# A change to a kernel

A Trainium2 kernel in Tile. Each change is traced through the code before it is run; then its result is given, and at the end why.

## The inputs

From the reference program:

~~~python
D_MODEL = 2048
BATCH = 1
SEQ = 512
DEPTH = 1
DEC_BATCH = 8
DEC_SEQ = 1
PAST_LEN = 4096
PAGE_SIZE = 128
HEAD_DIM = 64
D_MIX = D_MODEL
D_ATTN = D_MIX // 2
D_CONV = D_MIX - D_ATTN
N_HEADS = D_ATTN // HEAD_DIM
CONV_GROUPS = D_CONV // HEAD_DIM
CONV_WIDTH = 3
D_FF = 4 * D_MODEL
DILATED_CONFIGS = ((128, 1), (512, 4), (2048, 16))
ATTN_WINDOW = max(w for w, _ in DILATED_CONFIGS)
N_BUCKETS = 32
MAX_DISTANCE = 2048
Q_BLOCK = 128
EPS = 1e-6
ATTN_SCALE = HEAD_DIM ** -0.5
D_IN = 3 * D_ATTN + 3 * D_CONV
kernel_name = "hymba_dilated_swa_shortconv_decoder_step"
_drawn_inputs = setup_inputs
def setup_inputs(seed: int = 0) -> dict:
    key = jax.random.key(seed)
    ks = jax.random.split(key, 17)
    wb = min(ATTN_WINDOW, PAST_LEN)
    f32 = jnp.float32
    def nrm(k, shape, scale=1.0):
        return jax.random.normal(k, shape, f32) * scale
    return {
        "x_prompt": nrm(ks[0], (BATCH, SEQ, D_MODEL)),
        "x_sample": nrm(ks[1], (DEC_BATCH, DEC_SEQ, D_MODEL)),
        "state_attn_k": nrm(ks[2], (DEPTH, DEC_BATCH, wb, N_HEADS, HEAD_DIM)),
        "state_attn_v": nrm(ks[3], (DEPTH, DEC_BATCH, wb, N_HEADS, HEAD_DIM)),
        "state_conv": nrm(ks[4], (DEPTH, DEC_BATCH, CONV_WIDTH - 1, D_CONV)),
        "rel_bias": nrm(ks[5], (N_BUCKETS, N_HEADS), 0.5),
        "norm_mix": 1.0 + nrm(ks[6], (DEPTH, D_MODEL), 0.05),
        "w_in": nrm(ks[7], (DEPTH, D_MODEL, D_IN), D_MODEL ** -0.5),
        "q_norm": 1.0 + nrm(ks[8], (DEPTH, HEAD_DIM), 0.05),
        "k_norm": 1.0 + nrm(ks[9], (DEPTH, HEAD_DIM), 0.05),
        "conv_w": nrm(ks[10], (DEPTH, CONV_WIDTH, D_CONV), CONV_WIDTH ** -0.5),
        "attn_out_norm": 1.0 + nrm(ks[11], (DEPTH, D_ATTN), 0.05),
        "conv_out_norm": 1.0 + nrm(ks[12], (DEPTH, D_CONV), 0.05),
        "w_out": nrm(ks[13], (DEPTH, D_MIX, D_MODEL), D_MIX ** -0.5),
        "norm_mlp": 1.0 + nrm(ks[14], (DEPTH, D_MODEL), 0.05),
        "w_up": nrm(ks[15], (DEPTH, D_MODEL, D_FF), D_MODEL ** -0.5),
        "w_down": nrm(ks[16], (DEPTH, D_FF, D_MODEL), 0.8 * D_FF ** -0.5),
    }
def setup_inputs(seed=0):
    import zlib
    import numpy as np
    out = dict(_drawn_inputs(seed))
    spreads = {}
    factors = {}
    for name, (base, spread) in spreads.items():
        noise = np.random.default_rng([zlib.crc32(name.encode()), seed]).standard_normal(out[name].shape)
        drawn = base * np.exp(spread * noise) if base else spread * noise
        out[name] = __import__('jax').numpy.asarray(drawn.astype(out[name].dtype))
    for name, factor in factors.items():
        out[name] = (out[name] * factor).astype(out[name].dtype)
    return out
~~~

## The kernel

This version passes the check below. Parts that the changes do not touch are left out, as marked.

~~~python
import math
from collections import deque
from functools import partial
from itertools import chain
from contextlib import ExitStack
import numpy as np
import concourse.bass as bass
import concourse.tile as tile
from concourse import mybir
from concourse._compat import with_exitstack
import concourse._compat as _compat
def _warn_once_fixed(msg, *args, **kwargs):
    kwargs.pop("level", None)
    pass
_compat.warn_once_per_call_stack = _warn_once_fixed
_compat.log.warn_once_per_call_stack = _warn_once_fixed
try:
    import concourse.bass as _b
    _b.log.warn_once_per_call_stack = _warn_once_fixed
except Exception:
    pass
F32 = mybir.dt.float32
F32R = mybir.dt.float32r
AF = mybir.ActivationFunctionType
OP = mybir.AluOpType
AX = mybir.AxisListType
D = 2048
SEQ = 512
NB = 8
TOK = SEQ + NB
HT = TOK // 2
H = 16
E = 64
DA = H * E
FF = 8192
WB = 2048
KT = D // 128
EPS = 1e-6
NEG = -1e30
N_BUCKETS = 32
CONFIGS = ((128, 1), (512, 4), (2048, 16))
LN_EXP_SET = 6
# ... lines 43 to 45 left out
GROUPS = ((1920, 1, 128), (1536, 4, 96), (0, 16, 96))
NP = (128, 97, 96)
GOFF = (0, 128, 225)
NKEY = 321
def _buckets(dist):
    n_exact = N_BUCKETS // 2
    dist = np.asarray(dist)
    large = n_exact + (np.log(np.maximum(dist, 1) / n_exact) / np.log(2048 / n_exact)
                       * (N_BUCKETS - n_exact)).astype(np.int32)
    large = np.minimum(large, N_BUCKETS - 1)
    return np.where(dist < n_exact, dist, large).astype(np.int32)
def _count(d):
    return sum(1 for w, s in CONFIGS if d >= 0 and d <= w and d % s == 0)
def _dist_constants(dists):
    oh = np.zeros((N_BUCKETS, len(dists)), np.float32)
    lc = np.full((len(dists),), NEG, np.float32)
    bk = _buckets(np.maximum(dists, 0))
    for i, d in enumerate(dists):
        n = _count(d)
        if n:
            oh[bk[i], i] = 1.0
            lc[i] = math.log(n)
    return oh, lc
@with_exitstack
def hymba_kernel(ctx, tc, xT, wi, wo, wu, wd, state_k, state_v, sconv, relb, relrep, ohp, lcp, ohd, lcd,
                 gains, qkg, convw, yT, okT, ovT, ocp, oks, ovs, ocs):
    nc = tc.nc
    V, S, P, T, SP = nc.vector, nc.scalar, nc.gpsimd, nc.tensor, nc.sync
    cst = ctx.enter_context(tc.tile_pool(name="cst", bufs=1))
    sl = ctx.enter_context(tc.tile_pool(name="sl", bufs=3))
    wk = ctx.enter_context(tc.tile_pool(name="wk", bufs=1))
    dr = ctx.enter_context(tc.tile_pool(name="dr", bufs=1, space=bass.MemoryType.DRAM))
    p1 = ctx.enter_context(tc.tile_pool(name="p1", bufs=2, space=bass.MemoryType.PSUM))
    p2_scope = ExitStack()
    p2 = p2_scope.enter_context(tc.tile_pool(name="p2", bufs=2, space=bass.MemoryType.PSUM))
    ctx.enter_context(tc.manual_schedule())
    S.add_instruction(mybir.InstLoadActFuncSet(name=nc.get_next_instruction_name(),
                                               act_func_set_id=LN_EXP_SET, ins=[], outs=[]))
    def wt(shape=(128, 2, HT), name="w"):
        return wk.tile(list(shape), F32, name=name, tag="w", bufs=16)
    def gt(shape, name="g"):
        return wk.tile(list(shape), F32, name=name, tag="g", bufs=4)
    def flat(t):
        return t.rearrange("p a b -> p (a b)")
    R0 = cst.tile([128, 2, 8, 2, HT], F32R, name="R0")
    R1 = cst.tile([128, 2, 8, 2, HT], F32R, name="R1")
    R2 = cst.tile([128, 2, 8, 2, HT], F32R, name="R2", tag="R2")
    R3 = cst.tile([128, 8, 2, HT], F32, name="R3", tag="R3")
    R0f, R1f, R2f = (r.rearrange("p a b c d -> p (a b c d)") for r in (R0, R1, R2))
    stream = []
    stream += [wi[0, 0], wi[8, 0], wi[0, 1], wi[8, 1]]
# ... lines 97 to 100 left out
    NS = len(stream)
    raws, his, los = {}, {}, {}
    pos = [0]
    LA = 2
    CL = (WB - 1) * DA // 16
    CC = CL // 23
    copies = [(src, dst, b, i) for b in range(NB) for src, dst in ((state_k, oks), (state_v, ovs)) for i in range(23)]
    copies = deque(copies)
    def copy_chunk():
        if copies:
            src, dst, b, i = copies.popleft()
            a = bass.AP(tensor=src.tensor, offset=src.offset + (b * WB + 1) * DA + i * CC, ap=[[CL, 16], [1, CC]])
            o = bass.AP(tensor=dst.tensor, offset=dst.offset + b * WB * DA + i * CC, ap=[[CL, 16], [1, CC]])
            SP.dma_start(o, a)
    def load(i):
        if i < NS and i not in raws:
            raws[i] = sl.tile([128, 8, 128], F32, name="raw", bufs=3)
            SP.dma_start(raws[i], stream[i])
    def split_part(i, h):
        S.activation(his[i][:, h], raws[i][:, h], AF.Copy)
        V.tensor_tensor(los[i][:, h], raws[i][:, h], his[i][:, h].bitcast(F32), OP.subtract)
    def split(i):
        if i < NS and i not in his:
            load(i)
            his[i] = sl.tile([128, 8, 128], F32R, name="whi")
            los[i] = sl.tile([128, 8, 128], F32R, name="wlo")
            split_part(i, slice(0, 8))
            del raws[i]
    def next_half():
        i = pos[0]
        pos[0] += 1
        split(i)
        split(i + 1)
        load(i + LA + 1)
        if i >= 12 and not 46 <= i < 96:
            copy_chunk()
            if i % 5 == 0:
                copy_chunk()
        return his.pop(i), los.pop(i)
    bg, bgn = deque(), deque()
    done = {"scores": 0}
    def advance(q):
        while q:
            try:
                next(q[0])
                return
            except StopIteration:
                q.popleft()
    def step():
        for e in bgn:
            e[0] -= 1
        if bgn and bgn[0][0] < 0 and done["scores"] >= bgn[0][1]:
            try:
                next(bgn[0][2])
            except StopIteration:
                bgn.popleft()
        advance(bg)
    def drain():
        while bg or bgn:
            step()
    def wait(n):
        for _ in range(n):
            yield
    def mm():
        return p1.tile([128, 2, 512], F32, name="mm", bufs=2)
    def wtile():
        return p2.tile([128, 512], F32, name="pw", bufs=3)
    def stile():
        return p2.tile([128, 512], F32, name="pS", bufs=1)
    def block(ps, wh, wl, k, xh, xl, start, stop, bgs=True):
        for n, (a, b) in enumerate(((wh, xh), (wh, xl), (wl, xh))):
            for t in range(2):
                T.matmul(ps[t][:, :HT] if isinstance(ps, tuple) else ps[:, t, :HT], a[:, k, :], b[:, t, :],
                         start=start and n == 0, stop=stop and n == 2)
                if bgs and (n, t) in ((1, 0), (2, 1)):
                    step()
        if bgs and k == 3:
            split(pos[0] + 1)
    g_all = cst.tile([128, 3, KT], F32, name="g_all")
    S.dma_start(g_all, gains)
    xt = {}
    def load_x(k):
        xt[k] = wt(name="xt")
        SP.dma_start(xt[k], xT[:, k])
    load_x(0)
    for i in range(2):
        raws[i] = sl.tile([128, 8, 128], F32, name="raw", bufs=3)
    for h in range(2):
        for i in range(2):
            SP.dma_start(raws[i][:, 4 * h:4 * h + 4], stream[i][:, 4 * h:4 * h + 4])
        load_x(1 + 2 * h)
        load_x(2 + 2 * h)
    load_x(5)
    load(2)
    load_x(6)
    load_x(7)
    qkgt = cst.tile([128, 2], F32, name="qkgt")
    relt = cst.tile([32, H], F32, name="relt")
    cwt = cst.tile([128, 3, 8], F32, name="cwt")
    sct = cst.tile([128, 8, 2, NB], F32, name="sct")
    ident = cst.tile([128, 128], F32, name="ident")
    P.memset(ident, 1.0)
    P.affine_select(ident, ident, pattern=[[-1, 128]], compare_op=OP.is_equal, fill=0.0, base=0,
                    channel_multiplier=1)
    bd = cst.tile([128, 128], F32R, name="bd")
    V.memset(bd.bitcast(F32), 0.0)
    V.memset(bd[0:64, 0:64].bitcast(F32), 1.0 / E)
    V.memset(bd[64:128, 64:128].bitcast(F32), 1.0 / E)
    ones_d = cst.tile([128, 128], F32, name="ones_d")
    V.memset(ones_d, 1.0 / D)
    ones_a = cst.tile([128, 128], F32, name="ones_a")
    V.memset(ones_a, 1.0 / DA)
    sel = cst.tile([128, 256], F32R, name="sel")
    V.memset(sel.bitcast(F32), 0.0)
    V.memset(sel[:, 127:128].bitcast(F32), 1.0)
    epst = cst.tile([128, 1], F32, name="epst")
    V.memset(epst, EPS)
    def rsqrt(out, st, tmp):
        S.activation(tmp, st, AF.Ln, bias=epst)
        S.activation(tmp, tmp, AF.Exp, scale=-0.5)
        V.scalar_tensor_tensor(out, st, EPS, tmp, op0=OP.add, op1=OP.mult)
        V.scalar_tensor_tensor(out, out, -0.5, tmp, op0=OP.mult, op1=OP.mult)
        V.scalar_tensor_tensor(out, out, 1.5, tmp, op0=OP.add, op1=OP.mult)
    def rstd_gen(out, accs, ones, lead=0):
        yield from wait(lead)
        for t in range(2):
            st = wtile()
            for i, acc in enumerate(accs):
                T.matmul(st[:, :HT], ones, acc[:, t, :], start=i == 0, stop=i == len(accs) - 1)
            tmp = wk.tile([128, HT], F32, name="h", bufs=4)
            rsqrt(out[:, t, :], st[:, :HT], tmp)
            yield
    def split_act(hi, lo, src, g):
        S.activation(hi, src, AF.Copy, scale=g)
        V.scalar_tensor_tensor(lo, src, g, hi.bitcast(F32), op0=OP.mult, op1=OP.subtract)
    def xg(k):
        r = R0 if k < 8 else R1
        return r[:, 0, k % 8], r[:, 1, k % 8]
    accs = [wt(name="acc") for _ in range(2)]
    ps0 = [mm(), mm()]
    def x_tile(k):
        if k + 8 < KT:
            load_x(k + 8)
        x = xt.pop(k)
        hi, lo = xg(k)
        split_act(hi, lo, x, g_all[:, 0, k:k + 1])
        acc = accs[k % 2]
        sq = acc if k < 2 else wt(name="sq")
        if k < 2:
            P.tensor_tensor(sq, x, x, OP.mult)
        else:
            S.activation(sq, x, AF.Square)
            V.tensor_tensor(acc, acc, sq, OP.add)
    rstd = wt(name="rstd")
    for i in range(2):
        his[i] = sl.tile([128, 8, 128], F32R, name="whi")
        los[i] = sl.tile([128, 8, 128], F32R, name="wlo")
    his[3], los[3] = (R2f[:, i * 1024:(i + 1) * 1024].rearrange("p (k n) -> p k n", k=8) for i in range(2))
    x_tile(0)
    for i in range(2):
        split_part(i, slice(0, 4))
    x_tile(1)
    for k in range(KT):
        if k + 2 < KT:
            x_tile(k + 2)
        if k == 0:
            for i in range(2):
                split_part(i, slice(4, 8))
                del raws[i]
            load(3)
        elif k == 3:
            split(2)
            load(4)
            for t_, src in ((qkgt, qkg), (relt, relb), (cwt, convw), (sct, sconv)):
                SP.dma_start(t_, src)
        elif k == 5:
            split_part(3, slice(0, 8))
            del raws[3]
            load(5)
        elif k == 9:
            split(4)
        if k == 15:
            for _ in rstd_gen(rstd, accs, ones_d):
                pass
        hi, lo = xg(k)
        for i in range(2):
            wi_ = i + (2 if k >= 8 else 0)
            block(ps0[i], his[wi_], los[wi_], k % 8, hi, lo, k == 0, k == KT - 1, bgs=False)
    for i in range(4):
        del his[i], los[i]
    pos[0] = 4
    V.tensor_scalar(qkgt[:, 0:1], qkgt[:, 0:1], E ** -0.5, None, op0=OP.mult)
    scr_rr = dr.tile([H, 640], F32, name="scr_rr")
    scr_T = dr.tile([128, 8, 2, 512], F32, name="scr_T")
    scr_qkv = dr.tile([NB, 3, DA], F32, name="scr_qkv")
    in_scr = set()
    def toeplitz(j):
        in_scr.add(j)
        SP.dma_start(scr_T[:, j].rearrange("p h c -> h p c"),
                     bass.AP(tensor=scr_rr.tensor, offset=scr_rr.offset + 2 * j * 640 + 127,
                             ap=[[640, 2], [-1, 128], [1, 512]]))
    def load_T(j):
        assert j in in_scr
        TB[j] = gt([128, 2, 512], name="T")
        SP.dma_start(TB[j], scr_T[:, j])
    def bias_gen():
        oh = gt([32, 640], name="oh")
        SP.dma_start(oh, ohp)
        lc = gt([H, 640], name="lc")
        SP.dma_start(lc, lcp)
        yield
        rr = gt([H, 640], name="rr")
        for t in range(2):
            st = wtile()
            T.matmul(st[:H, :320], relt, oh[:, t * 320:(t + 1) * 320], start=True, stop=True)
            V.tensor_tensor(rr[:, t * 320:(t + 1) * 320], st[:H, :320], lc[:, t * 320:(t + 1) * 320], OP.add)
            yield
        SP.dma_start(scr_rr, rr)
        yield from wait(8)
        toeplitz(0)
        toeplitz(1)
    bg.append(bias_gen())
    qh, ql, kh, kl = (R2f[:, i * TOK:(i + 1) * TOK] for i in range(4))
    pth = R2f[:, 2080:2080 + 2048].rearrange("p (s t) -> p s t", s=4)
    ptl = R2f[:, 4128:4128 + 2048].rearrange("p (s t) -> p s t", s=4)
    vh = R2f[:, 6176:6176 + 512].rearrange("p (s f) -> p s f", s=4)
    vl = R2f[:, 6688:6688 + 512].rearrange("p (s f) -> p s f", s=4)
    RAW, TB = {}, {}
    def norm_gen(j, raw, sq, gain, hi, lo, k_out):
        for t in range(2):
            st = wtile()
            for i in range(2):
                T.matmul(st[:, :HT], bd, sq[i][:, t, :], start=i == 0, stop=i == 1)
            yield from wait(3)
            r0 = wk.tile([128, HT], F32, name="h", bufs=4)
            S.activation(r0, st[:, :HT], AF.Ln, bias=epst)
            S.activation(r0, r0, AF.Exp, scale=-0.5)
            t1 = wk.tile([128, HT], F32, name="h", bufs=4)
            V.scalar_tensor_tensor(t1, st[:, :HT], EPS, r0, op0=OP.add, op1=OP.mult)
            V.scalar_tensor_tensor(raw[:, t, :], raw[:, t, :], gain, r0, op0=OP.mult, op1=OP.mult)
            V.scalar_tensor_tensor(t1, t1, -0.5, r0, op0=OP.mult, op1=OP.mult)
            V.scalar_tensor_tensor(raw[:, t, :], t1, 1.5, raw[:, t, :], op0=OP.add, op1=OP.mult)
            yield from wait(3)
        S.activation(hi, flat(raw), AF.Copy)
        V.tensor_tensor(lo, flat(raw), hi.bitcast(F32), OP.subtract)
        if k_out is not None:
            SP.dma_start(k_out, flat(raw)[:, :SEQ])
        done["norm", j] = done.get(("norm", j), 0) + 1
    def attn_gen(j):
        while done.get(("norm", j)) != 2:
            yield
        if j not in TB:
            load_T(j)
        yield from wait(1 if j else 10)
        st = wtile()
        for i in range(3):
            T.transpose(st[:NB, i * 128:(i + 1) * 128], flat(RAW[i, j])[:, SEQ:], ident)
        yield from wait(3)
        stg = wt((NB, 3, 128), name="stg")
        S.activation(stg.rearrange("p a b -> p (a b)"), st[:NB, :384], AF.Copy)
        SP.dma_start(scr_qkv[:, :, j * 128:(j + 1) * 128], stg)
        st = wtile()
        for s in range(4):
            T.transpose(st[:, s * 128:(s + 1) * 128], flat(RAW[2, j])[:, s * 128:(s + 1) * 128], ident)
        yield from wait(3)
        sv = st.rearrange("p (s f) -> p s f", s=4)
        S.activation(vh, sv, AF.Copy)
        V.tensor_tensor(vl, sv, vh.bitcast(F32), OP.subtract)
        yield
        pt = {}
        def score(hp, tb):
            w = (tb + 1) * 128
            r = slice(hp * E, (hp + 1) * E)
            q = slice(tb * 128, (tb + 1) * 128)
            s = stile()
            for n, (a, b) in enumerate(((qh, kh), (qh, kl), (ql, kh))):
                T.matmul(s[:, :w], a[r, q], b[r, :w], start=n == 0, stop=n == 2)
            lg = wt((128, 512), name="lg")
            sm = wk.tile([128, 4], F32, name="sm", bufs=8)
            V.tensor_tensor_reduce(out=lg[:, :w], in0=s[:, :w], in1=TB[j][:, hp, 512 - w:], scale=1.0, scalar=-3e38,
                                   op0=OP.add, op1=OP.max, accum_out=sm[:, 0:1])
            V.tensor_scalar(sm[:, 1:2], sm[:, 0:1], -1.0, None, op0=OP.mult)
            S.activation(lg[:, :w], lg[:, :w], AF.Exp, bias=sm[:, 1:2], accum_out=sm[:, 2:3])
            pt[hp, tb] = lg, sm
        def norm_p(hp, tb):
            w = (tb + 1) * 128
            lg, sm = pt[hp, tb]
            V.reciprocal(sm[:, 3:4], sm[:, 2:3])
            V.tensor_scalar(lg[:, :w], lg[:, :w], sm[:, 3:4], None, op0=OP.mult)
        def trans(hp, tb):
            lg, sm = pt.pop((hp, tb))
            st = wtile()
            for s in range(tb + 1):
                T.transpose(st[:, s * 128:(s + 1) * 128], lg[:, s * 128:(s + 1) * 128], ident)
            sv = st.rearrange("p (s t) -> p s t", s=4)[:, :tb + 1]
            q = slice(tb * 128, (tb + 1) * 128)
            S.activation(pth[:, :tb + 1, q], sv, AF.Copy)
            V.tensor_tensor(ptl[:, :tb + 1, q], sv, pth[:, :tb + 1, q].bitcast(F32), OP.subtract)
        def pv(hp):
            st = wtile()
            for s in range(4):
                for n, (a, b) in enumerate(((vh, pth), (vh, ptl), (vl, pth))):
                    T.matmul(st[:, s * 128:], a[:, s, :], b[:, s, s * 128:], start=s == 0 and n == 0,
                             stop=s == 3 and n == 2, skip_group_check=True)
                yield
            r = slice(hp * E, (hp + 1) * E)
            S.activation(flat(R3[:, j])[r, :SEQ], st[r, :], AF.Copy)
            yield
        seq = [(hp, tb) for hp in range(2) for tb in range(4)]
        for n in range(len(seq) + 3):
            if n < len(seq):
                score(*seq[n])
            if 1 <= n <= len(seq):
                norm_p(*seq[n - 1])
            if n == len(seq) - 1:
                done["scores"] = j + 1
            yield from wait(3)
            if n == 7:
                yield from wait(3)
                if j < 6:
                    toeplitz(j + 2)
                yield from pv(0)
            if n >= 3:
                trans(*seq[n - 3])
            yield from wait(3)
        yield from wait(5)
        yield from pv(1)
    def ev_qkv(t, j, ps):
        raw = wt(name="raw")
        RAW[t, j] = raw
        if isinstance(ps, tuple):
            for h in range(2):
                V.tensor_tensor(raw[:, h], ps[h][:, :HT], rstd[:, h], OP.mult)
        else:
            V.tensor_tensor(raw, ps[:, :, :HT], rstd, OP.mult)
        if t == 1 and j:
            load_T(j)
        if t < 2:
            sh, sl_ = (wk.tile([128, 2, HT], F32R, name="sq", tag=g_, bufs=n_) for g_, n_ in (("w", 16), ("g", 4)))
            S.activation(sh, raw, AF.Square)
            sq = wt(name="tmp")
            P.tensor_tensor(sq, raw, raw, OP.mult)
            P.tensor_tensor(sl_, sq, sh.bitcast(F32), OP.subtract)
            hi, lo = (qh, ql) if t == 0 else (kh, kl)
            bgn.append([24 if j else 30, j, norm_gen(j, raw, (sh, sl_), qkgt[:, t:t + 1], hi, lo, okT[:, j] if t else None)])
        else:
            SP.dma_start(ovT[:, j], flat(raw)[:, :SEQ])
            bg.append(attn_gen(j))
    def proj(ev, ps=None):
        ps = ps or mm()
        for h in range(2):
            wh, wl = next_half()
            for k in range(8):
                hi, lo = xg(8 * h + k)
                block(ps, wh, wl, k, hi, lo, h == 0 and k == 0, h == 1 and k == 7)
        ev(ps)
    ev_qkv(0, 0, ps0[0])
    ev_qkv(1, 0, ps0[1])
    for j in range(8):
        for t in range(3):
            if j or t == 2:
                proj(lambda ps: ev_qkv(t, j, ps), None if j else (stile(), wtile()))
    def dec_gen():
        yield from wait(20)
        new_k, new_v = scr_qkv[:, 1], scr_qkv[:, 2]
        for src, dst in ((new_k, oks), (new_v, ovs)):
            SP.dma_start(bass.AP(tensor=dst.tensor, offset=dst.offset + (WB - 1) * DA, ap=[[WB * DA, NB], [1, DA]]), src)
        tiles = {}
        def load_q(b):
            for i in range(2):
                tiles["q", b, i] = wt((128, 8, E), name="qb")
                SP.dma_start(tiles["q", b, i].rearrange("p h e -> p (h e)"),
                             bass.AP(tensor=scr_qkv.tensor, offset=scr_qkv.offset + b * 3 * DA + i * 512,
                                     ap=[[0, 128], [1, 512]]))
        def load_kv(src, new, kind, b, g):
            r0, dr_, n = GROUPS[g]
            t = gt([128, H, E], name="kv")
            tiles[kind, b, g] = t
            f = t.rearrange("p h e -> p (h e)")
            SP.dma_start(f[:n], bass.AP(tensor=src.tensor, offset=src.offset + (b * WB + r0) * DA,
                                        ap=[[dr_ * DA, n], [1, DA]]))
            if g == 1:
                SP.dma_start(f[96:97], new[b:b + 1])
        sc = wt((128, 3, 128), name="sc")
        items = [(b, g) for b in range(NB) for g in range(3)]
        def pre(n):
            if n < len(items):
                b, g = items[n]
                if g == 0:
                    load_q(b)
                load_kv(state_k, new_k, "k", b, g)
        pre(0)
        pre(1)
        yield from wait(12)
        for n in range(len(items) + 1):
            if n < len(items):
                b, g = items[n]
                t = tiles["k", b, g]
# ... lines 499 to 502 left out
            if n:
                b, g = items[n - 1]
                t = tiles.pop(("k", b, g))
                V.tensor_reduce(sc[:NP[g], g, b * H:(b + 1) * H], t[:NP[g]], axis=AX.X, op=OP.add)
            pre(n + 2)
            yield from wait(3)
        yield from wait(6)
        st = wtile()
        for g in range(3):
            T.transpose(st[:, GOFF[g]:GOFF[g] + NP[g]], sc[:NP[g], g, :], ident[:NP[g], :NP[g]])
        oh = gt([32, NKEY], name="oh")
        SP.dma_start(oh, ohd)
        lc = wt((128, NKEY), name="lc")
        SP.dma_start(lc, lcd)
        rp = wt((32, 128), name="rp")
        SP.dma_start(rp, relrep)
        yield from wait(12)
        sb = stile()
        T.matmul(sb[:, :NKEY], rp, oh, start=True, stop=True)
        yield from wait(2)
        V.tensor_tensor(lc, sb[:, :NKEY], lc, OP.add)
        sm = wk.tile([128, 4], F32, name="sm", bufs=8)
        lg = wt((128, NKEY), name="lg")
        V.tensor_tensor_reduce(out=lg, in0=st[:, :NKEY], in1=lc, scale=1.0, scalar=-3e38,
                               op0=OP.add, op1=OP.max, accum_out=sm[:, 0:1])
        V.tensor_scalar(sm[:, 1:2], sm[:, 0:1], -1.0, None, op0=OP.mult)
        S.activation(lg, lg, AF.Exp, bias=sm[:, 1:2], accum_out=sm[:, 2:3])
        yield from wait(2)
        yield from wait(2)
        V.reciprocal(sm[:, 3:4], sm[:, 2:3])
        V.tensor_scalar(lg, lg, sm[:, 3:4], None, op0=OP.mult)
        yield from wait(2)
        yield from wait(2)
        st = wtile()
        for g in range(3):
            T.transpose(st[:NP[g], g * 128:(g + 1) * 128], lg[:, GOFF[g]:GOFF[g] + NP[g]], ident)
        pT = wt((128, 3, 128), name="pT")
        yield from wait(2)
        for g in range(3):
            S.activation(pT[:NP[g], g, :], st[:NP[g], g * 128:(g + 1) * 128], AF.Copy)
        loaded = set()
        def prev(n):
            if n < len(items) and n not in loaded:
                loaded.add(n)
                load_kv(state_v, new_v, "v", *items[n])
        od = [wtile(), wtile()]
        prev(0)
        prev(1)
        yield from wait(12)
        for n in range(len(items) + 1):
            if n < len(items):
                b, g = items[n]
                t = tiles["v", b, g]
# ... lines 556 to 558 left out
            if n and items[n - 1][1]:
                b, g = items[n - 1]
                a = tiles["v", b, 0]
                V.tensor_tensor(a[:NP[g]], a[:NP[g]], tiles.pop(("v", b, g))[:NP[g]], OP.add)
                if g == 2:
                    a = tiles.pop(("v", b, 0)).rearrange("p h e -> p (h e)")
                    parts = []
                    for i in range(2):
                        ah, al = (wk.tile([128, 512], F32R, name="ah", tag="w", bufs=16) for _ in range(2))
                        S.activation(ah, a[:, i * 512:(i + 1) * 512], AF.Copy)
                        V.tensor_tensor(al, a[:, i * 512:(i + 1) * 512], ah.bitcast(F32), OP.subtract)
                        parts += [ah, al]
                    prev(n + 2)
                    yield from wait(13)
                    for m, t in enumerate(parts):
                        T.matmul(od[m // 2], sel[:, 127 - b:255 - b], t, start=b == 0 and m % 2 == 0,
                                 stop=b == NB - 1 and m % 2 == 1)
            prev(n + 2)
            yield from wait(3)
        os = [wt((NB, 512), name="os") for _ in range(2)]
        for i in range(2):
            S.activation(os[i], od[i][:NB], AF.Copy)
        yield from wait(4)
        st = wtile()
        for f in range(8):
            T.transpose(st[:, f * NB:(f + 1) * NB], os[f // 4][:, f % 4 * 128:f % 4 * 128 + 128], ident[:NB, :NB])
        yield from wait(2)
        S.activation(R3.rearrange("p k a b -> p k (a b)")[:, :, SEQ:],
                     st[:, :64].rearrange("p (f b) -> p f b", f=8), AF.Copy)
    cp_o = cst.tile([128, 8, 2], F32, name="cp_o")
    cs_o = cst.tile([128, 8, 2, NB], F32, name="cs_o")
    CV = {}
    def ev_conv(t, j, ps):
        if t == 0:
            CV["v"] = wt(name="vc")
            V.tensor_tensor(CV["v"], ps[:, :, :HT], rstd, OP.mult)
        elif t == 1:
            gc = wt(name="gc")
            V.tensor_tensor(gc, ps[:, :, :HT], rstd, OP.mult)
            up = wt((128, TOK + 2), name="up")
            P.memset(up[:, 0:2], 0.0)
            V.tensor_tensor(up[:, 2:], flat(gc), flat(CV.pop("v")), OP.mult)
            y = wt(name="y")
            yf = flat(y)
            V.tensor_scalar(yf, up[:, 2:], cwt[:, 2, j:j + 1], None, op0=OP.mult)
            for i in (1, 0):
                V.scalar_tensor_tensor(yf[:, :SEQ], up[:, i:i + SEQ], cwt[:, i, j:j + 1], yf[:, :SEQ],
                                       op0=OP.mult, op1=OP.add)
                V.scalar_tensor_tensor(yf[:, SEQ:], sct[:, j, i, :], cwt[:, i, j:j + 1], yf[:, SEQ:],
                                       op0=OP.mult, op1=OP.add)
            P.tensor_copy(cp_o[:, j, :], up[:, SEQ:SEQ + 2])
            P.tensor_copy(cs_o[:, j, 0, :], sct[:, j, 1, :])
            P.tensor_copy(cs_o[:, j, 1, :], up[:, SEQ + 2:])
            CV["y"] = y
        else:
# ... lines 614 to 620 left out
            else:
                sq = wt(name="sq")
                S.activation(sq, c, AF.Square)
                V.tensor_tensor(CV["acc"], CV["acc"], sq, OP.add)
    bg.append(dec_gen())
    for j in range(8):
        for t in range(3):
# ... lines 628 to 630 left out
    S.dma_start(ocs, cs_o)
    X1 = {k: (gt([128, 2, 2, HT], name="x1") if k % 2 == 0 else None) for k in range(8)}
    def x1(k):
        return X1[k - k % 2][:, k % 2] if k < 8 else R3[:, k - 8]
    rstd_c = wt(name="rstd_c")
    rstd_a = wt(name="rstd_a")
    def o_gen():
        acc = wt(name="acc_a")
        for k in range(8):
            sq = wt(name="sq") if k else acc
            S.activation(sq, R3[:, k], AF.Square)
            if k:
                V.tensor_tensor(acc, acc, sq, OP.add)
            yield from wait(4)
        yield from rstd_gen(rstd_a, [acc], ones_a, 8)
        for k in range(8):
            V.tensor_tensor(R3[:, k], R3[:, k], rstd_a, OP.mult)
            split_act(R0[:, 0, k], R0[:, 1, k], R3[:, k], g_all[:, 1, k:k + 1])
            yield from wait(14)
    bg.append(rstd_gen(rstd_c, [CV["acc"]], ones_a, 11))
    bg.append(o_gen())
    for o in range(16):
        xr = wt(name="xr")
# ... lines 654 to 660 left out
        if o == 15:
            drain()
        V.tensor_tensor(x1(o), tmp, xr, OP.add)
    OPS = ("B11", "T1", "T2", "B21", "T3", "B22", "T4")
    scr_x1 = dr.tile([128, KT, 2, HT], F32, name="scr_x1")
    scr_a = dr.tile([128, 8, 7, 4, HT], F32, name="scr_a")
    def slot(flat_ap, n, kts):
        size = 2 * kts * HT
        v = flat_ap[:, n * size:(n + 1) * size].rearrange("p (h k n) -> p h k n", h=2, k=kts)
        return v[:, 0], v[:, 1]
    def split2(hi, lo, src, eng=V):
        S.activation(hi, src, AF.Copy)
        eng.tensor_tensor(lo, src, hi.bitcast(F32), OP.subtract)
    XO = {"B11": slot(R1f, 0, 8), "T1": slot(R1f, 1, 8), "T2": slot(R2f, 0, 8), "B21": slot(R2f, 1, 8),
# ... lines 675 to 682 left out
    NG = len(groups)
    Q = {}
    def q_load(gi, o, h):
        if gi >= NG:
            return
        src = groups[gi][3][o, h]
        if o == 0:
            t = sl.tile([128, 8, 128], F32, name="raw", bufs=3)
# ... lines 691 to 700 left out
    def pieces(*qs):
        if any(isinstance(q, list) for q in qs):
            for i in range(2):
                yield tuple(q[i] if isinstance(q, list) else q[:, 4 * i:4 * i + 4] for q in qs)
        else:
            yield qs
    def on_vector(gi, i):
        if gi < 31:
            return gi >= 4
        return i in {31: (1, 3), 32: (3,)}.get(gi, (1, 2, 3, 4))
    def q_sum(gi, i):
        out, a, b, op = SUMS[i]
        if gi < NG:
            e = V if on_vector(gi, i) else P
            for o_, a_, b_ in pieces(Q[gi, *out], Q[gi, *a], Q[gi, *b]):
                e.tensor_tensor(o_, a_, b_, op)
    SUMS = {1: ((1, 0), (1, 0), (1, 1), OP.add),
# ... lines 718 to 720 left out
    AQ = ((0, 0), (1, 0), (0, 0), (0, 1), (1, 0), (0, 0), (1, 1))
    WHL = {}
    def q_split_gen(n, halves=False):
# ... lines 724 to 726 left out
        hi = sl.tile([128, 8, 128], F32R, name="whi")
        lo = sl.tile([128, 8, 128], F32R, name="wlo")
# ... lines 729 to 740 left out
    def q_split(n):
        next(q_split_gen(n), None)
# ... lines 743 to 760 left out
    def pair_a(i):
        xa = x1(i)
        V.tensor_tensor(xa[:, 1], xa[:, 1], xa[:, 0], OP.subtract)
        yield
        split2(XO["B11"][0][:, i], XO["B11"][1][:, i], xa[:, 0])
        yield
        split2(XO["T1"][0][:, i], XO["T1"][1][:, i], xa[:, 1])
        yield
    def pair_b(i):
        xa, xb = x1(i), x1(i + 8)
        V.tensor_tensor(xa[:, 1], xb[:, 1], xa[:, 1], OP.subtract)
        yield
        split2(XO["T2"][0][:, i], XO["T2"][1][:, i], xa[:, 1])
        yield
        split2(XO["B21"][0][:, i], XO["B21"][1][:, i], xb[:, 0])
        V.tensor_tensor(xa[:, 0], xa[:, 1], xa[:, 0], OP.subtract)
        V.tensor_tensor(xa[:, 1], xb[:, 0], xa[:, 1], OP.subtract)
        yield
    def square_gen(n, x1t):
        sq = wt(name="sq") if n else acc2
        S.activation(sq, x1t, AF.Square)
        if n:
            P.tensor_tensor(acc2, acc2, sq, OP.add)
        yield
    def out_done(n, o, ps):
        late = q_split_gen(2, True) if n == 15 else iter(())
# ... lines 787 to 790 left out
        S.activation(x1(o), x1t, AF.Copy, scale=g_all[:, 2, o:o + 1])
        next(late, None)
        bg.append(chain(wait(2), pair_b(o - 8) if n % 2 else pair_a(o)))
        if n >= 14:
            drain()
        if n == 15:
            bg.append(late_gen())
            bg.append(chain(wait(24), square_gen(n, x1t)))
        else:
            next(square_gen(n, x1t), None)
# ... lines 801 to 820 left out
    p3 = ctx.enter_context(tc.tile_pool(name="p3", bufs=2, space=bass.MemoryType.PSUM))
    def late_gen():
# ... lines 823 to 829 left out
        t4 = cst.tile([128, 2, 8, HT], F32R, name="T4x", tag="R3")
# ... lines 831 to 836 left out
    RA = {}
    KEPT = ("B11", "B21", "T3", "B22")
    def a_load(c, names=OPS):
        RA.setdefault(c, {})
        if c and "B11" in names:
            t = cst.tile([128, 4, 4, HT], F32, name="ra", tag="R3")
            RA[c].update({name: [(0, 4, t[:, i])] for i, name in enumerate(KEPT)})
        for name in names:
            if name not in RA[c]:
                RA[c][name] = [(k, k + 2, wt((128, 2, HT), name="ra")) for k in (0, 2)]
            for k0, k1, v in RA[c][name]:
                SP.dma_start(v, scr_a[:, c, OPS.index(name), k0:k1])
    def put(c, name, src):
        s_ = free_slots.popleft()
        DO[c, name] = s_
        for k0, k1, v in src:
            if isinstance(s_, list):
                for i in range(2):
                    v_ = v if k1 - k0 == 2 else v[:, 2 * i:2 * i + 2]
                    if k0 <= 2 * i < k1:
                        split2(s_[0][i], s_[1][i], v_)
            else:
                split2(s_[0][:, k0:k1], s_[1][:, k0:k1], v)
    def op_gen(c):
        for i, name in enumerate(OPS):
            put(c, name, RA[c].pop(name))
            if c == 0:
                a_load(c, OPS[i + 3:i + 4])
            yield
    def op_view(s_):
        if isinstance(s_, list):
            return tuple((lambda kt, h=h: s_[h][kt // 2][:, kt % 2, :]) for h in range(2))
        return tuple((lambda kt, h=h: s_[h][:, kt, :]) for h in range(2))
    def product(n, ps, x, kts):
        wh, wl = WHL.pop(n)
        for k in range(8):
            r, kt = divmod(k, kts)
            for m, (a, b) in enumerate(((wh, x[0]), (wh, x[1]), (wl, x[0]))):
                T.matmul(ps[:, r, :HT], a[:, k, :], b(kt),
                         start=n % 7 in ((0, 1, 3) if kts == 8 else (0, 1)) and kt == 0 and m == 0,
                         stop=kt == kts - 1 and m == 2, skip_group_check=True)
                if m:
                    step()
    FIRST = 3
    rstd2, rstd2sq = wt(name="rstd2"), wt(name="rstd2sq")
    relu, todo, A12 = deque(), deque(), {}
    def out_a(k, names, src):
        i = [OPS.index(name) for name in names]
        SP.dma_start(scr_a[:, k // 8, i[0]:i[-1] + 1:max(1, i[-1] - i[0]), k % 4], src)
    def square_out(t, k, n, late=False):
        if late:
            V.tensor_tensor(t, t, rstd2sq, OP.mult)
# ... lines 889 to 903 left out
    def sum_t1(a, k):
        V.tensor_tensor(a[:, 0], a[:, 1], a[:, 0], OP.subtract)
        out_a(k, ("T1",), a[:, 0:1])
    def sum_t2(t2, a, b):
        V.tensor_tensor(t2[:, 0], b[:, 1], a[:, 0], OP.subtract)
    def sum_t3(a, b, k):
        V.tensor_tensor(a[:, 1], b[:, 1], a[:, 1], OP.subtract)
        out_a(k, ("T3",), a[:, 1:2])
    def sum_t4(t2, b, k):
        V.tensor_tensor(t2[:, 1], b[:, 0], t2[:, 0], OP.subtract)
        out_a(k, ("T2", "T4"), t2)
# ... lines 915 to 917 left out
    ACCT = (3, 10, 17, 24)
    LOADS = ((0, 3), (0, 6), (1, 2), (1, 5), (2, 1), (2, 4), (3, 0))
    for n in range(7 * NG):
        gi, pi = divmod(n, 7)
        kind, c, g, _ = groups[gi]
        if pi == 0:
            pa, pb = (p1, p3) if gi % 2 == 0 else (p3, p1)
            nm = {p1: "mm", p3: "mn"}
            A_ = pa.tile([128, 2, 512], F32, name=nm[pa], bufs=2)
            if kind == "up":
                cs = [wt(name="cs") for _ in range(2)]
        elif pi == 1:
            D_ = pb.tile([128, 2, 512], F32, name=nm[pb], bufs=2)
        elif pi == 3 and kind == "up":
            C_ = pa.tile([128, 2, 512], F32, name=nm[pa], bufs=2)
# ... lines 933 to 937 left out
        if kind == "up":
# ... lines 939 to 966 left out
            if gi == 2 and pi == 4:
                st = p3.tile([128, 2, 512], F32, name="mn", bufs=2)
                for t in range(2):
                    T.matmul(st[:, t, :HT], ones_d, acc2[:, t, :], start=True, stop=True)
                for t in range(2):
                    rsqrt(rstd2[:, t], st[:, t, :HT], wk.tile([128, HT], F32, name="h", bufs=4))
                V.tensor_tensor(rstd2sq, rstd2, rstd2, OP.mult)
        else:
# ... lines 975 to 977 left out
            if pi == 0:
                C_ = pa.tile([128, 2, 512], F32, name=nm[pa], bufs=2)
# ... lines 980 to 991 left out
        if n == 31 * 7 + 3:
            acc = cst.tile([128, KT, 2, HT], F32, name="yacc", tag="R2")
# ... lines 994 to 996 left out
        for _ in range(2):
# ... lines 998 to 1007 left out
        elif kind == "down":
            if g == 3:
                free_slots.append(DO.pop((c, OPS[pi])))
            if c == 0 and (g, pi) in ((0, 0), (1, 0)):
                free_slots.append([[wk.tile([128, 2, HT], F32R, name="wo", tag="w", bufs=16)
# ... lines 1013 to 1026 left out
def kernel(x_prompt, x_sample, state_attn_k, state_attn_v, state_conv, rel_bias,
# ... lines 1028 to 1033 left out
    A = lambda a: np.asarray(a)
    C = np.ascontiguousarray
    def cols(v):
        return A(v).reshape(-1, 128).T
# ... lines 1038 to 1041 left out
    ins = {
# ... lines 1043 to 1051 left out
        "relrep": np.tile(rel, (1, NB)),
        "ohp": oh_p,
        "lcp": np.tile(lc_p, (H, 1)),
        "ohd": oh_d,
        "lcd": np.tile(lc_d, (128, 1)),
        "gains": np.stack([cols(norm_mix), np.concatenate([cols(attn_out_norm), cols(conv_out_norm)], 1),
                           cols(norm_mlp)], 1),
        "qkg": np.stack([np.tile(A(q_norm).reshape(E), 2), np.tile(A(k_norm).reshape(E), 2)], 1),
# ... lines 1060 to 1072 left out
    for name, a in ins.items():
        a = C(a)
        arrays[name] = a
        args.append(nc.dram_tensor(name, a.shape, _mybir.dt.from_np(a.dtype), kind="ExternalInput").ap())
    for name, shape in outs.items():
        args.append(nc.dram_tensor(name, shape, _mybir.dt.float32, kind="ExternalOutput").ap())
# ... lines 1079 to 1088 left out
~~~

## The check

Each version is built for the chip and then run in the instruction-level simulator with its race detector on. The run must end, and the outputs must be finite and agree with the reference within bounds. A version can fail by a data race, a semaphore race, a deadlock, NaN or inf, wrong values, a read of memory that it has not written, or a refusal by the build. The simulator fills memory that was never written with NaN and refuses most reads of bytes that still belong to an earlier tile. Tile gives a tile its slot at its first write; tiles of one tag take their slots in the order in which the code first writes them, while other ready work may be reordered; a deadlock over slots is found when the kernel is built.

## Change 1, to the kernel above

~~~diff
--- before.py
+++ after.py
@@ -164,9 +164,9 @@
     def mm():
         return p1.tile([128, 2, 512], F32, name="mm", bufs=2)
     def wtile():
-        return p2.tile([128, 512], F32, name="pw", bufs=3)
+        return p2.tile([128, 512], F32, name="pw", bufs=2)
     def stile():
-        return p2.tile([128, 512], F32, name="pS", bufs=1)
+        return p2.tile([128, 512], F32, name="pS", bufs=2)
     def block(ps, wh, wl, k, xh, xl, start, stop, bgs=True):
         for n, (a, b) in enumerate(((wh, xh), (wh, xl), (wl, xh))):
             for t in range(2):
@@ -182,6 +182,12 @@
     def load_x(k):
         xt[k] = wt(name="xt")
         SP.dma_start(xt[k], xT[:, k])
+    relt = cst.tile([32, H], F32, name="relt")
+    S.dma_start(relt, relb)
+    oh = gt([32, 640], name="oh")
+    S.dma_start(oh, ohp)
+    lc = gt([H, 640], name="lc")
+    S.dma_start(lc, lcp)
     load_x(0)
     for i in range(2):
         raws[i] = sl.tile([128, 8, 128], F32, name="raw", bufs=3)
@@ -195,7 +201,6 @@
     load_x(6)
     load_x(7)
     qkgt = cst.tile([128, 2], F32, name="qkgt")
-    relt = cst.tile([32, H], F32, name="relt")
     cwt = cst.tile([128, 3, 8], F32, name="cwt")
     sct = cst.tile([128, 8, 2, NB], F32, name="sct")
     ident = cst.tile([128, 128], F32, name="ident")
@@ -251,6 +256,24 @@
         else:
             S.activation(sq, x, AF.Square)
             V.tensor_tensor(acc, acc, sq, OP.add)
+    scr_rr = dr.tile([H, 640], F32, name="scr_rr")
+    scr_T = dr.tile([128, 8, 2, 512], F32, name="scr_T")
+    scr_qkv = dr.tile([NB, 3, DA], F32, name="scr_qkv")
+    in_scr = set()
+    def toeplitz(j):
+        in_scr.add(j)
+        SP.dma_start(scr_T[:, j].rearrange("p h c -> h p c"),
+                     bass.AP(tensor=scr_rr.tensor, offset=scr_rr.offset + 2 * j * 640 + 127,
+                             ap=[[640, 2], [-1, 128], [1, 512]]))
+    def load_T(j):
+        assert j in in_scr
+        TB[j] = gt([128, 2, 512], name="T")
+        SP.dma_start(TB[j], scr_T[:, j])
+    rr = gt([H, 640], name="rr")
+    for t in range(2):
+        st = wtile()
+        T.matmul(st[:H, :320], relt, oh[:, t * 320:(t + 1) * 320], start=True, stop=True)
+        V.tensor_tensor(rr[:, t * 320:(t + 1) * 320], st[:H, :320], lc[:, t * 320:(t + 1) * 320], OP.add)
     rstd = wt(name="rstd")
     for i in range(2):
         his[i] = sl.tile([128, 8, 128], F32R, name="whi")
@@ -271,14 +294,22 @@
         elif k == 3:
             split(2)
             load(4)
-            for t_, src in ((qkgt, qkg), (relt, relb), (cwt, convw), (sct, sconv)):
+            for t_, src in ((qkgt, qkg), (cwt, convw), (sct, sconv)):
                 SP.dma_start(t_, src)
         elif k == 5:
             split_part(3, slice(0, 8))
             del raws[3]
             load(5)
+            load(6)
         elif k == 9:
             split(4)
+            load(7)
+        elif k == 11:
+            SP.dma_start(scr_rr, rr)
+        elif k == 12:
+            split(5)
+            toeplitz(0)
+            toeplitz(1)
         if k == 15:
             for _ in rstd_gen(rstd, accs, ones_d):
                 pass
@@ -290,41 +321,16 @@
         del his[i], los[i]
     pos[0] = 4
     V.tensor_scalar(qkgt[:, 0:1], qkgt[:, 0:1], E ** -0.5, None, op0=OP.mult)
-    scr_rr = dr.tile([H, 640], F32, name="scr_rr")
-    scr_T = dr.tile([128, 8, 2, 512], F32, name="scr_T")
-    scr_qkv = dr.tile([NB, 3, DA], F32, name="scr_qkv")
-    in_scr = set()
-    def toeplitz(j):
-        in_scr.add(j)
-        SP.dma_start(scr_T[:, j].rearrange("p h c -> h p c"),
-                     bass.AP(tensor=scr_rr.tensor, offset=scr_rr.offset + 2 * j * 640 + 127,
-                             ap=[[640, 2], [-1, 128], [1, 512]]))
-    def load_T(j):
-        assert j in in_scr
-        TB[j] = gt([128, 2, 512], name="T")
-        SP.dma_start(TB[j], scr_T[:, j])
-    def bias_gen():
-        oh = gt([32, 640], name="oh")
-        SP.dma_start(oh, ohp)
-        lc = gt([H, 640], name="lc")
-        SP.dma_start(lc, lcp)
-        yield
-        rr = gt([H, 640], name="rr")
-        for t in range(2):
-            st = wtile()
-            T.matmul(st[:H, :320], relt, oh[:, t * 320:(t + 1) * 320], start=True, stop=True)
-            V.tensor_tensor(rr[:, t * 320:(t + 1) * 320], st[:H, :320], lc[:, t * 320:(t + 1) * 320], OP.add)
-            yield
-        SP.dma_start(scr_rr, rr)
-        yield from wait(8)
-        toeplitz(0)
-        toeplitz(1)
-    bg.append(bias_gen())
     qh, ql, kh, kl = (R2f[:, i * TOK:(i + 1) * TOK] for i in range(4))
     pth = R2f[:, 2080:2080 + 2048].rearrange("p (s t) -> p s t", s=4)
     ptl = R2f[:, 4128:4128 + 2048].rearrange("p (s t) -> p s t", s=4)
-    vh = R2f[:, 6176:6176 + 512].rearrange("p (s f) -> p s f", s=4)
-    vl = R2f[:, 6688:6688 + 512].rearrange("p (s f) -> p s f", s=4)
+    vv = R2f[:, 6176:6176 + 1024].rearrange("p (h s c e) -> p h s c e", h=2, s=4, c=2)
+    def late(j, tb):
+        if tb < 2 and j < 7:
+            return flat(R3[:, 7])[:, 128 * tb:128 * tb + 256]
+        if tb == 2 and j < 6:
+            return flat(R3[:, 6])
+        return wt((128, 512), name="lg")
     RAW, TB = {}, {}
     def norm_gen(j, raw, sq, gain, hi, lo, k_out):
         for t in range(2):
@@ -363,19 +369,23 @@
         for s in range(4):
             T.transpose(st[:, s * 128:(s + 1) * 128], flat(RAW[2, j])[:, s * 128:(s + 1) * 128], ident)
         yield from wait(3)
-        sv = st.rearrange("p (s f) -> p s f", s=4)
-        S.activation(vh, sv, AF.Copy)
-        V.tensor_tensor(vl, sv, vh.bitcast(F32), OP.subtract)
+        sv = st.rearrange("p (s h e) -> p h s e", s=4, h=2)
+        S.activation(vv[:, :, :, 0], sv, AF.Copy)
+        V.tensor_tensor(vv[:, :, :, 1], sv, vv[:, :, :, 0].bitcast(F32), OP.subtract)
         yield
         pt = {}
-        def score(hp, tb):
+        def products(tb):
             w = (tb + 1) * 128
-            r = slice(hp * E, (hp + 1) * E)
             q = slice(tb * 128, (tb + 1) * 128)
-            s = stile()
+            ss = [stile() for _ in range(2)]
             for n, (a, b) in enumerate(((qh, kh), (qh, kl), (ql, kh))):
-                T.matmul(s[:, :w], a[r, q], b[r, :w], start=n == 0, stop=n == 2)
-            lg = wt((128, 512), name="lg")
+                for hp in range(2):
+                    r = slice(hp * E, (hp + 1) * E)
+                    T.matmul(ss[hp][:, :w], a[r, q], b[r, :w], start=n == 0, stop=n == 2)
+            return ss
+        def score(hp, tb, s):
+            w = (tb + 1) * 128
+            lg = late(j, tb) if hp else wt((128, 512), name="lg")
             sm = wk.tile([128, 4], F32, name="sm", bufs=8)
             V.tensor_tensor_reduce(out=lg[:, :w], in0=s[:, :w], in1=TB[j][:, hp, 512 - w:], scale=1.0, scalar=-3e38,
                                    op0=OP.add, op1=OP.max, accum_out=sm[:, 0:1])
@@ -399,31 +409,37 @@
         def pv(hp):
             st = wtile()
             for s in range(4):
-                for n, (a, b) in enumerate(((vh, pth), (vh, ptl), (vl, pth))):
-                    T.matmul(st[:, s * 128:], a[:, s, :], b[:, s, s * 128:], start=s == 0 and n == 0,
-                             stop=s == 3 and n == 2, skip_group_check=True)
+                for n, b in enumerate((pth, ptl)):
+                    T.matmul(st[:, s * 128:], vv[:, hp, s].rearrange("p c e -> p (c e)"), b[:, s, s * 128:],
+                             start=s == 0 and n == 0, stop=s == 3 and n == 1, skip_group_check=True)
                 yield
             r = slice(hp * E, (hp + 1) * E)
-            S.activation(flat(R3[:, j])[r, :SEQ], st[r, :], AF.Copy)
+            o = flat(R3[:, j])[r, :SEQ]
+            S.activation(o, st[:E, :], AF.Copy)
+            V.tensor_tensor(o, st[E:, :], o, OP.add)
             yield
-        seq = [(hp, tb) for hp in range(2) for tb in range(4)]
-        for n in range(len(seq) + 3):
-            if n < len(seq):
-                score(*seq[n])
-            if 1 <= n <= len(seq):
-                norm_p(*seq[n - 1])
-            if n == len(seq) - 1:
+        for tb in range(4):
+            ss = products(tb)
+            for hp in range(2):
+                score(hp, tb, ss[hp])
+            yield from wait(4)
+            if tb == 3:
                 done["scores"] = j + 1
+            for hp in range(2):
+                norm_p(hp, tb)
+            yield from wait(4)
+            if tb:
+                trans(0, tb - 1)
             yield from wait(3)
-            if n == 7:
-                yield from wait(3)
-                if j < 6:
-                    toeplitz(j + 2)
-                yield from pv(0)
-            if n >= 3:
-                trans(*seq[n - 3])
-            yield from wait(3)
+        if j < 6:
+            toeplitz(j + 2)
+        trans(0, 3)
         yield from wait(5)
+        yield from pv(0)
+        for tb in range(4):
+            trans(1, tb)
+            yield from wait(4)
+        yield from wait(2)
         yield from pv(1)
     def ev_qkv(t, j, ps):
         raw = wt(name="raw")
~~~

### Trace

1. Hunks in order.
 - `pw` goes 3→2, `pS` goes 1→2.
 - `relt`, `oh`, `lc` are allocated and loaded early on the scalar queue.
 - `relt`'s old allocation goes.
 - The scratch DRAM tiles, `toeplitz`, `load_T` and the `rr` computation move ahead of the k loop.
 - In the loop: extra `load(6)`, `load(7)`, `split(5)`, the `scr_rr` store at k=11, toeplitz at k=12.
 - `bias_gen` goes. `vh`/`vl` become `vv`. `late` puts some logits in `R3`.
 - `products` interleaves both heads into two `stile`s.
 - `pv` uses 128 weight columns and adds two halves.
 - The attention schedule is rewritten.

2. PSUM space. `mm` is 2 bufs of 2 banks = 4. `pw` 2 + `pS` 2 = 4. Total 8 banks, unchanged.

3. Early bias. `oh`, `lc`, `rr` take 3 of 4 `g` slots; the next `g` user is the `sl_` tile in `ev_qkv(0, 0, ...)`. `relt` is filled by `S.dma_start(relt, relb)` before `T.matmul(st[:H, :320], relt, ...)`. Both are F32 with K=32, as before. The vector adds wait only on DMAs and those matmuls, so there is no cycle. `load_T` names `TB`, assigned later, but the first call is inside `attn_gen(0)`, after `RAW, TB = {}, {}`. `toeplitz(0)` does not need it. The store to `scr_rr` at k=11 precedes its reads at k=12, and these are tile accesses that Tile orders.

4. Weight slots. Does a fourth raw appear?
 - Raws 0, 1, 2 are live first; 0 and 1 are dropped at k=0, then 3 loads.
 - k=3 drops 2 and loads 4. k=5 drops 3 and loads 5 and 6: live 4, 5, 6 = 3.
 - k=9 drops 4 and loads 7: live 5, 6, 7. k=12 drops 5.
 - `whi`/`wlo`: 0, 1, 2 are in the pool and 3 is in `R2f`. `split(4)` at k=9 needs the slot of 0, whose last use is block k=7, already emitted. `split(5)` at k=12 takes that of 1, same last use. Live then: 2, 4, 5.
 - After the loop `pos[0] = 4`. `next_half` does split(4) and split(5) as no-ops, and `load(7)` finds it in `raws`. Inside the first half at k==3, `split(6)` needs the slot of 2, whose last use was k=15.
 - Next, i=5 loads 8, so raws are 7 and 8. The index sequence stays consistent.

5. `pw` with two slots. Which tiles overlap?
 - j=0, t=2: the projection holds one `stile` and one `wtile`. A proj has 16 blocks × 2 = 32 steps. The norm entry starts at 30 and runs when negative, at step 31, taking the second slot. Its second tile comes 6 steps later, after `ev_qkv(2, 0, ...)` has read the projection banks. `products(0)` comes later still.
 - Middle j: `norm_gen` for j+1 starts only after `done["scores"]` is j+1, so it can overlap `trans` or `pv` of j. That is one norm tile and one attention tile.
 - Even if slots went in strict rotation: a norm tile at x is last read at x+3 and the next comes at x+6. `pv` takes a tile at s and evacuates at s+4. Trans tiles come 4 steps apart. With a norm tile at x and trans at x and x+4, the norm tile is read by x+3.
 - The slots close without a matmul waiting on a later one.

6. The decode part of `pw`. `od = [wtile(), wtile()]` holds both slots for the V sweep. Could another user come in? `advance` works only on `q[0]`, and the rstd and output generators are appended only after `drain()` has run `dec_gen` to its end. `norm_gen` for j=7 ended before `attn_gen(7)` passed its `done` test. The following `st = wtile()` is written after the `os[i]` copies. The omitted score and product lines of `dec_gen` are not touched by this diff.

7. `products`. Heads use partitions 0–63 and 64–127 of `qh`/`kh`, i.e. different row tiles. The Trainium skill's PSUM page says different row tiles writing one bank × quadrant collide. Here `ss = [stile() for _ in range(2)]` gives each head its own bank. Each bank gets start at n=0 and stop at n=2. The next tb's pair waits on the vector reads of the previous pair, already issued.

8. `late` regions. A row of `R3` holds 2·260 = 520 floats. tb=0 uses columns 0:128 of row 7; tb=1 uses 128:384; tb=2 uses 0:384 of row 6. They are disjoint. Row 7 is used for j<7 and row 6 for j<6, while outputs reach row j only at the end of attention j. At j=6, tb=2 gets a `w` tile; at j=7, all four do. For the next j, `score(1, 0)` rewrites row 7 after `trans(1, 0)` has read it, and Tile tracks the tile. Decode output writes columns 512:520 only, later.

9. `w` slots (16). At j=7, tb=3: two head-0 logits, four head-1 logits, `rstd`, and a few conv tiles. Attention 7 starts around step 70 of its period and ends its trans about 60 steps later, so only the first conv tiles meet it. For middle j: `rstd`, five tiles of the next j, one `tmp`, and about three or four logits, some 11. Both are below 16. `g`: TB[j-1], `sl_` q, TB[j], `sl_` k = 4, as large as before; scores of j-1 end about step 19 of the period, before the norms need anything.

10. `vv` layout. 2·4·2·64 = 1024 floats from 6176 to 7200, within 8320. Writers: `vv[:, :, :, 0]` and `[..., 1]`, each [128, 2, 4, 64], from `sv` as h step 64, s step 128, e step 1. That is three free dims; the Trainium skill's DVE operand page gives `tensor_tensor` three 3-D patterns, so it fits. Matmul weight `vv[:, hp, s]` is 128 contiguous columns: high in 0–63, low in 64–127. All were written before `pv(0)`.

11. `pv` arithmetic. Output rows 0–63 hold vh·(pth+ptl), rows 64–127 vl·(pth+ptl). The sum adds only the tiny vl·ptl term. s=0 n=0 starts over all 512 columns of all four quadrants, so later narrower column writes accumulate. Key block s is read from query s·128 on, which `trans` filled for tb ≥ s.

12. Evacuation operands. `S.activation(o, st[:E, :])` reads PSUM at partition 0 and writes partition 0 or 64. `V.tensor_tensor(o, st[E:, :], o, OP.add)` has one PSUM and one SBUF input. Is the start mismatch refused? The Vector page's refusal compares SBUF inputs only, and its hang rule needs two SBUF tensor inputs. One PSUM input is allowed. The add depends on the activation's `o`, so the two engines do not read the bank together. Output aliases input exactly and F32 with a PSUM input excludes the two-port mode.

13. Head order. `trans(0, *)` finishes with `trans(0, 3)`, then `pv(0)` emits all matmuls before `trans(1, 0)` rewrites `pth`. Each `norm_p` precedes its `trans`. `sm` has 8 slots, two per tb. `toeplitz(j + 2)` is emitted near step 122 and `load_T(j + 2)` near 224, so the assert holds.

14. Weighing: no fault was followed to a failure. The riskiest new access is the cross-partition sum from `st[E:, :]`, closed by its single SBUF input and the dependence through `o`. Next is `pw` at two slots, closed by the step counts of step 5. Forecast: the version passes.

Verdict before the run: it passes the check (chance of passing: 85 in 100).

### Result

The version passed the check. It also gave the right result on a Trainium2 chip.

## Why change 1 passed

A near version deadlocked:

~~~text
DeadlockException: Deadlock detected!
Tile rr_502 (needed by I-505, InstTensorTensor from kernel.py::316) is waiting for a slot of tag 'g' of pool 'wk' (bufs=4); all of that tag's slots are held by lc_497, oh_495, sq_471, sq_479.
Tile pw_509 (needed by I-510, InstMatmult from kernel.py::315) is waiting for a slot of tag 'pw' (without tag= or offset=, a tile's tag is its name) of pool 'p2' (bufs=2); all of that tag's slots are held by pw_485, pw_503.
If the tiles on a line above must be live at the same time, raise bufs= for their tag or give some of them another tag.
  line 1088, in kernel: with _tile.TileContext(nc) as tc:
~~~

From that version to this one (the hunks that bear on the fault; 3 others are left out):

~~~diff
--- before.py
+++ after.py
@@ -183,4 +183,10 @@
         xt[k] = wt(name="xt")
         SP.dma_start(xt[k], xT[:, k])
+    relt = cst.tile([32, H], F32, name="relt")
+    S.dma_start(relt, relb)
+    oh = gt([32, 640], name="oh")
+    S.dma_start(oh, ohp)
+    lc = gt([H, 640], name="lc")
+    S.dma_start(lc, lcp)
     load_x(0)
     for i in range(2):
@@ -252,4 +257,22 @@
             S.activation(sq, x, AF.Square)
             V.tensor_tensor(acc, acc, sq, OP.add)
+    scr_rr = dr.tile([H, 640], F32, name="scr_rr")
+    scr_T = dr.tile([128, 8, 2, 512], F32, name="scr_T")
+    scr_qkv = dr.tile([NB, 3, DA], F32, name="scr_qkv")
+    in_scr = set()
+    def toeplitz(j):
+        in_scr.add(j)
+        SP.dma_start(scr_T[:, j].rearrange("p h c -> h p c"),
+                     bass.AP(tensor=scr_rr.tensor, offset=scr_rr.offset + 2 * j * 640 + 127,
+                             ap=[[640, 2], [-1, 128], [1, 512]]))
+    def load_T(j):
+        assert j in in_scr
+        TB[j] = gt([128, 2, 512], name="T")
+        SP.dma_start(TB[j], scr_T[:, j])
+    rr = gt([H, 640], name="rr")
+    for t in range(2):
+        st = wtile()
+        T.matmul(st[:H, :320], relt, oh[:, t * 320:(t + 1) * 320], start=True, stop=True)
+        V.tensor_tensor(rr[:, t * 320:(t + 1) * 320], st[:H, :320], lc[:, t * 320:(t + 1) * 320], OP.add)
     rstd = wt(name="rstd")
     for i in range(2):
@@ -278,6 +301,14 @@
             del raws[3]
             load(5)
+            load(6)
         elif k == 9:
             split(4)
+            load(7)
+        elif k == 11:
+            SP.dma_start(scr_rr, rr)
+        elif k == 12:
+            split(5)
+            toeplitz(0)
+            toeplitz(1)
         if k == 15:
             for _ in rstd_gen(rstd, accs, ones_d):
@@ -291,38 +322,14 @@
     pos[0] = 4
     V.tensor_scalar(qkgt[:, 0:1], qkgt[:, 0:1], E ** -0.5, None, op0=OP.mult)
-    scr_rr = dr.tile([H, 640], F32, name="scr_rr")
-    scr_T = dr.tile([128, 8, 2, 512], F32, name="scr_T")
-    scr_qkv = dr.tile([NB, 3, DA], F32, name="scr_qkv")
-    in_scr = set()
-    def toeplitz(j):
-        in_scr.add(j)
-        SP.dma_start(scr_T[:, j].rearrange("p h c -> h p c"),
-                     bass.AP(tensor=scr_rr.tensor, offset=scr_rr.offset + 2 * j * 640 + 127,
-                             ap=[[640, 2], [-1, 128], [1, 512]]))
-    def load_T(j):
-        assert j in in_scr
-        TB[j] = gt([128, 2, 512], name="T")
-        SP.dma_start(TB[j], scr_T[:, j])
-    def bias_gen():
-        oh = gt([32, 640], name="oh")
-        SP.dma_start(oh, ohp)
-        lc = gt([H, 640], name="lc")
-        SP.dma_start(lc, lcp)
-        yield
-        rr = gt([H, 640], name="rr")
-        for t in range(2):
-            st = wtile()
-            T.matmul(st[:H, :320], relt, oh[:, t * 320:(t + 1) * 320], start=True, stop=True)
-            V.tensor_tensor(rr[:, t * 320:(t + 1) * 320], st[:H, :320], lc[:, t * 320:(t + 1) * 320], OP.add)
-            yield
-        SP.dma_start(scr_rr, rr)
-        yield from wait(8)
-        toeplitz(0)
-        toeplitz(1)
-    bg.append(bias_gen())
     qh, ql, kh, kl = (R2f[:, i * TOK:(i + 1) * TOK] for i in range(4))
     pth = R2f[:, 2080:2080 + 2048].rearrange("p (s t) -> p s t", s=4)
     ptl = R2f[:, 4128:4128 + 2048].rearrange("p (s t) -> p s t", s=4)
     vv = R2f[:, 6176:6176 + 1024].rearrange("p (h s c e) -> p h s c e", h=2, s=4, c=2)
+    def late(j, tb):
+        if tb < 2 and j < 7:
+            return flat(R3[:, 7])[:, 128 * tb:128 * tb + 256]
+        if tb == 2 and j < 6:
+            return flat(R3[:, 6])
+        return wt((128, 512), name="lg")
     RAW, TB = {}, {}
     def norm_gen(j, raw, sq, gain, hi, lo, k_out):
~~~

The near version broke in the bias block with `pw` cut to `bufs=2`. It still ran that block in `bias_gen`, during the `j == 0`, `t == 2` projection.

The message gives the held slots. `sq_471` and `sq_479` are likely the `sl_` tiles of q and k, and with `oh_495` and `lc_497` they fill tag `g`. `pw_485` is likely the projection's `wtile()`, and `pw_503` the first bias product. The cycle:

- The first add (I-505) needs a slot for `rr_502`.
- `oh_495` would free one, but only after the second bias matmul (I-510) reads it.
- I-510 needs `pw_509`.
- `pw_503` is released only by I-505.

The `sq` tiles cannot help, since their reading matmuls come later on the tensor queue.

The starting kernel had the same `bias_gen`. There `bufs=3` gave the second matmul a bank, so `oh` could be freed and `rr` could take its slot.

Here `rr = gt([H, 640], name="rr")` and its loop stand before the k loop. `oh`, `lc` and `rr` take three of four `g` slots, no `sl_` exists, and no projection holds a `pw`. `SP.dma_start(scr_rr, rr)` at `k == 11` ends `rr` before `ev_qkv(0, 0, ps0[0])`. The deciding rule, that a tile waits while every slot of its tag is held, comes from the message.

The trace in hindsight. The forecast was right. Step 3 decided it: three of four `g` slots, and adds that wait only on DMAs and the bias matmuls. It did not join this to the two `pw` slots or see that `oh` is the slot `rr` may need; the final ranking put another access first.

Step 5 is false in "Trans tiles come 4 steps apart". That holds among the head-1 tiles; `trans(0, 0)` to `trans(0, 2)` are 11 apart, and `trans(0, 3)` follows `trans(0, 2)` after 3.

Step 9 is false in "ends its trans about 60 steps later": by the printed waits, `trans(1, 3)` comes 74 steps after `attn_gen` passes its `done` test, and `trans(1, 0)` 62. Its `w` total is an estimate that partly rests on the left-out `ev_conv` lines; step 6 leans on left-out `dec_gen` lines. The build settles that neither deadlocks. The chip result supports the PSUM evacuation of step 12.

To carry over. When a PSUM tag loses a slot, check each generator that issues several matmuls before its output tile has a slot: find whether a later matmul must run to free an input in that output's tag, and what else holds both tags then.
